# A change to a kernel

A Trainium2 kernel in raw Bass. Each change is traced through the code before it is run; then its result is given, and at the end why.

## The inputs

From the reference program:

~~~python
D_MODEL = 1024
BATCH = 1
SEQ = 2048
DEPTH = 2
DEC_BATCH = 8
DEC_SEQ = 16
PAST_LEN = 128
CHUNK = 64
N_PAST_CHUNKS = 8
PAST_BAND = N_PAST_CHUNKS * CHUNK
BAND = (N_PAST_CHUNKS + 1) * CHUNK
MIX_WIDTH = 3 * D_MODEL // 4
X_WIDTH = D_MODEL // 4
D_INNER = MIX_WIDTH + X_WIDTH
HD_A = 64
H_A = MIX_WIDTH // HD_A
REL_CLIP = 128
DK_B = 128
DV_B = 128
H_B = MIX_WIDTH // DK_B
H_X = 4
HD_X = X_WIDTH // H_X
N_MEM = 256
N_MIXERS = 2
N_A = (DEPTH + 1) // 2
N_B = DEPTH // 2
D_PROJ = 3 * MIX_WIDTH + X_WIDTH + D_INNER
EPS = 1e-6
NEG = -1e30
F32 = jnp.float32
kernel_name = 'hybrid_streaming_encoder_step'
_drawn_inputs = setup_inputs
def setup_inputs(seed: int = 0) -> dict:
    key = jax.random.key(seed)
    ks = jax.random.split(key, 18)
    band_len = min(PAST_BAND, PAST_LEN)
    def nrm(k, shape, s=1.0):
        return s * jax.random.normal(k, shape, F32)
    return {
        'x_prompt': nrm(ks[0], (BATCH, SEQ, D_MODEL)),
        'x_sample': nrm(ks[1], (DEC_BATCH, DEC_SEQ, D_MODEL)),
        'cache_a_k': nrm(ks[2], (N_A, DEC_BATCH, band_len, H_A, HD_A)),
        'cache_a_v': nrm(ks[3], (N_A, DEC_BATCH, band_len, H_A, HD_A)),
        'state_b': nrm(ks[4], (N_B, DEC_BATCH, H_B, DK_B, DV_B), 0.3),
        'cache_mem_k': nrm(ks[5], (DEPTH, DEC_BATCH, N_MEM, H_X, HD_X)),
        'cache_mem_v': nrm(ks[6], (DEPTH, DEC_BATCH, N_MEM, H_X, HD_X)),
        'mem_prompt': nrm(ks[7], (BATCH, N_MEM, D_MODEL)),
        'ln_g': 1.0 + nrm(ks[8], (DEPTH, D_MODEL), 0.02),
        'w_in': nrm(ks[9], (DEPTH, D_MODEL, D_PROJ), D_MODEL ** -0.5),
        'w_out': nrm(ks[10], (DEPTH, D_INNER, D_MODEL), D_INNER ** -0.5),
        'rel_bias_table': nrm(ks[11], (N_A, H_A, 2 * REL_CLIP + 1), 0.5),
        'lower_bounds': nrm(ks[12], (N_B, MIX_WIDTH)),
        'hgrn_norm_g': 1.0 + nrm(ks[13], (N_B, MIX_WIDTH), 0.02),
        'mem_norm_g': 1.0 + nrm(ks[14], (DEPTH, D_MODEL), 0.02),
        'w_mem_kv': nrm(ks[15], (DEPTH, D_MODEL, 2 * X_WIDTH), D_MODEL ** -0.5),
        'final_g': 1.0 + nrm(ks[16], (D_MODEL,), 0.02),
    }
def setup_inputs(seed=0):
    import zlib
    import numpy as np
    out = dict(_drawn_inputs(seed))
    spreads = {}
    factors = {'hgrn_norm_g': 6.024, 'mem_norm_g': 2.773, 'final_g': 2.858}
    for name, (base, spread) in spreads.items():
        noise = np.random.default_rng([zlib.crc32(name.encode()), seed]).standard_normal(out[name].shape)
        drawn = base * np.exp(spread * noise) if base else spread * noise
        out[name] = __import__('jax').numpy.asarray(drawn.astype(out[name].dtype))
    for name, factor in factors.items():
        out[name] = (out[name] * factor).astype(out[name].dtype)
    return out
~~~

## The kernel

This version passes the check below. Parts that the changes do not touch are left out, as marked.

~~~python
from contextlib import ExitStack
import concourse.bass as bass
from concourse import mybir
F32 = mybir.dt.float32
F32R = mybir.dt.float32r
U32 = mybir.dt.uint32
ALU = mybir.AluOpType
ACT = mybir.ActivationFunctionType
AX_X = mybir.AxisListType.X
P = 128
D = 1024
KD = D // P
SEQ = 2048
NT = SEQ // P
TS = NT
NTOK = SEQ + P
SB, SL = 8, 16
MIX = 768
MG = MIX // P
HA, HD = 12, 64
HX = 4
NMEM = 256
XW = HX * HD
NG = (3 * MIX + XW + D) // P
CHUNK = 64
BAND = 640
# ... lines 27 to 29 left out
BIG = 1e30
GQ, GK, GV, GX, GG = 0, MG, 2 * MG, 3 * MG, 3 * MG + 2
BLOCKS = [(0, 512), (512, 512), (1024, 384), (1408, 384), (1792, 384)]
NBLK = len(BLOCKS)
def wait(eng, sem, value):
    if not (isinstance(value, int) and value <= 0):
        eng.wait_ge(sem, value)
# ... lines 37 to 50 left out
        self.nc, self.held, self.ctx, self._software = nc, [], ExitStack(), software
# ... lines 52 to 56 left out
    def software(self, name):
        return self._software.enter_context(self.nc.semaphore(name))
# ... lines 59 to 62 left out
                def _(pool):
                    for s in self.held:
                        pool.sem_clear(s)
# ... lines 66 to 68 left out
        self.sem, self.loads = sem(name), []
    def issue(self, sp):
        for out, src in self.loads:
            sp.dma_start(out, src).then_inc(self.sem, 16)
    def wait(self, eng):
        eng.wait_ge(self.sem, 16 * len(self.loads))
class Chain:
    def __init__(self, eng, sem):
        self.eng, self.sem, self.n = eng, sem, 0
# ... lines 78 to 81 left out
def hybrid_encoder(nc, x_prompt, x_sample, cache_a_k, cache_a_v, state_b, cache_mem_k, cache_mem_v, mem_prompt,
# ... lines 83 to 86 left out
    with top, nc.allow_non_contiguous_dma(reason="channel vectors onto partitions, and the small bias table"):
        def dram(name, shape):
            return nc.dram_tensor(name, shape, F32, kind="Internal").ap()
        def sb_in(ctx):
            return lambda name, shape, dt=F32: ctx.enter_context(nc.sbuf_tensor(name, shape, dt))
        def sb_far_in(ctx):
            return lambda name, shape, dt=F32: ctx.enter_context(nc.sbuf_tensor(name, shape, dt, side="right"))
        def ps_in(ctx):
            return lambda name, shape, dt=F32: ctx.enter_context(nc.psum_tensor(name, shape, dt))
        software = top.enter_context(ExitStack())
        sb = sb_in(top)
        proj = dram("proj", (NG, P, NTOK))
        kgate = dram("kgate", (MG, P, NTOK))
        x_mid = dram("x_mid", (NT + 1, P, D))
        ext = dram("ext", (HA, P, 768))
        ident = sb("ident", [P, P])
# ... lines 103 to 109 left out
        mem_kT = sb("mem_kT", [P, 2, 2, NMEM])
        mem_v = sb("mem_v", [P, 2, 2, XW])
# ... lines 112 to 132 left out
    ident, g_ln, g_mem, g_hgrn, lb, lb1 = (v[n] for n in ("ident", "g_ln", "g_mem", "g_hgrn", "lb", "lb1"))
    neg_half, seqmask, mem_kT, mem_v, ext = (v[n] for n in ("neg_half", "seqmask", "mem_kT", "mem_v", "ext"))
    mem_k_prompt, mem_v_prompt = v["mem_k_prompt"], v["mem_v_prompt"]
    s_cols, s_tab, s_mem, s_ext, s_out = (sem(f"su_{n}") for n in ("cols", "tab", "mem", "ext", "out"))
# ... lines 137 to 139 left out
    s_sq, s_ms, s_rs, s_xn, s_tp, s_ev, s_wg, s_kv, s_kvev, s_kt, s_ktev, s_lbx, s_lbe = (
        sem(f"su_{n}") for n in ("sq", "ms", "rs", "xn", "tp", "ev", "wg", "kv", "kvev", "kt", "ktev", "lbx", "lbe"))
    with ExitStack() as ctx:
        sb, ps = sb_in(ctx), ps_in(ctx)
# ... lines 144 to 149 left out
        rs = sb("rs", [P, 2])
# ... lines 151 to 158 left out
        TP = [ps(f"suTP{i}", [P, 512]) for i in range(4)]
# ... lines 160 to 279 left out
    s_sq, s_ms, s_rs, s_xn, s_tp, s_hi, s_lo = (sem(f"nt{l}_{n}") for n in ("sq", "ms", "rs", "xn", "tp", "hi", "lo"))
    with ExitStack() as ctx:
        sb, ps = sb_in(ctx), ps_in(ctx)
        xt = [sb(f"nt{l}_x{i}", [P, D]) for i in range(4)]
# ... lines 284 to 287 left out
        rs = sb(f"nt{l}_rs", [P, 4])
        TP = [[ps(f"nt{l}_tp{i}{h}", [P, 512]) for h in range(2)] for i in range(2)]
# ... lines 290 to 297 left out
            def _(sp):
                def body(t, p):
                    wait(sp, s_xn, t - 3)
                    sp.dma_start(xt[p][:], x_of(t)).then_inc(s_in[p], 16)
                tiles(sp, body)
                ahead.issue(sp)
# ... lines 304 to 321 left out
            def _(pool):
                def body(t, p):
                    pool.wait_ge(s_ms, t + 1)
                    wait(pool, s_xn, t - 3)
                    nc.gpsimd.tensor_tensor(rs[:, p:p + 1], ms[:, p:p + 1], neg_half[:, 0:1], ALU.pow).then_inc(s_rs, 1)
                tiles(pool, body)
# ... lines 328 to 353 left out
            def _(pe):
                def body(t, p):
                    pe.wait_ge(s_xn, t + 1)
                    wait(pe, s_lo, t * 2 - 2)
                    for k in range(KD):
                        ins = nc.tensor.transpose(TP[p % 2][k // 4][:, (k % 4) * P:(k % 4 + 1) * P],
                                                  xn[p % 2][:, k * P:(k + 1) * P], ident[:])
                        if k % 4 == 3:
                            ins.then_inc(s_tp, 1)
                tiles(pe, body)
# ... lines 364 to 369 left out
    plain, gate, forget = "plain", "gate", "forget"
# ... lines 371 to 376 left out
        sb, ps = sb_in(ctx), ps_in(ctx)
# ... lines 378 to 386 left out
            def _(pool):
                def body(i, _):
                    wait(pool, s_wg, i * 2)
                    pool.dma_start(wraw[:], w_pairs[i]).then_inc(s_w, 16)
                sweep(pool, 1, NG // 2, 1, body)
# ... lines 392 to 407 left out
                def high(c, p):
                    act.wait_ge(s_wg, c + 1)
                    wait(act, s_mm, (c - 1) * NBLK)
                    nc.scalar.copy(wh[p][:], wg[:]).then_inc(s_wh, 1)
# ... lines 412 to 436 left out
                def low(c, p):
                    wait(dve, s_w, (c - p) * 8)
                    wait(dve, s_wl, c)
                    nc.vector.tensor_tensor(wg[:], wraw[:, :, p * P:(p + 1) * P],
                                            g_ln[:, l].unsqueeze(2).to_broadcast([P, KD, P]), ALU.mult).then_inc(s_wg, 1)
                    dve.wait_ge(s_wh, c + 1)
                    nc.vector.tensor_tensor(wl[p][:], wg[:], wh[p][:].bitcast(F32), ALU.subtract).then_inc(s_wl, 1)
# ... lines 444 to 485 left out
    s_tp, s_ev = sem("ko_tp"), sem("ko_ev")
    jobs = [(g, t) for t in range(NT - 4, NT + 1) for g in (GK, GV)]
    with ExitStack() as ctx:
        sb, ps = sb_in(ctx), ps_in(ctx)
        src = [sb(f"ko_src{i}", [P, MG, P]) for i in range(2)]
        dst = [sb(f"ko_dst{i}", [P, MIX]) for i in range(2)]
        TP = [[ps(f"ko_tp{i}{h}", [P, 512]) for h in range(2)] for i in range(2)]
        with nc.Block() as block:
            @block.sync
            def _(sp):
                for n, (g, t) in enumerate(jobs):
                    wait(sp, s_tp, n - 1)
                    sp.dma_start(src[n % 2][:], proj[g:g + MG, :, t * P:(t + 1) * P].rearrange("g p n -> p g n")
                                 ).then_inc(s_in[n % 2], 16)
                    if n == len(jobs) - 4:
                        ahead.issue(sp)
            @block.gpsimd
            def _(pool):
                for n, (g, t) in enumerate(jobs):
                    pool.wait_ge(s_ev, 2 * n + 2)
                    if t == TS:
                        out = (a_k_sample if g == GK else a_v_sample)[0].rearrange("b s h d -> (b s) (h d)")
                    else:
                        r = (t - (NT - 4)) * P
                        out = (a_k_prompt if g == GK else a_v_prompt)[0, 0, r:r + P].rearrange("p h d -> p (h d)")
                    pool.dma_start(out, dst[n % 2][:]).then_inc(s_out[n % 2], 16)
                for i in range(2):
                    pool.wait_ge(s_out[i], 16 * (len(jobs) // 2))
            @block.tensor
            def _(pe):
                for n in range(len(jobs)):
                    pe.wait_ge(s_in[n % 2], 16 * (n // 2 + 1))
                    wait(pe, s_ev, 2 * n - 2)
                    for g in range(MG):
                        ins = nc.tensor.transpose(TP[n % 2][g // 3][:, (g % 3) * P:(g % 3 + 1) * P], src[n % 2][:, g], ident[:])
                    ins.then_inc(s_tp, 1)
            @block.vector
            def _(dve):
                for n in range(len(jobs)):
                    dve.wait_ge(s_tp, n + 1)
                    wait(dve, s_out[n % 2], 16 * (n // 2))
                    for h in range(2):
                        nc.vector.tensor_copy(dst[n % 2][:, h * 384:(h + 1) * 384], TP[n % 2][h][:, 0:384]).then_inc(s_ev, 1)
class Unit:
    def __init__(self, col, tiles, split, score, bias, pv, heads=(0,), at=None):
        self.col, self.tiles, self.split, self.score, self.bias, self.pv = col, tiles, split, score, bias, pv
        self.width = tiles * P
        self.heads = heads
        self.at = at
# ... lines 535 to 537 left out
    for cols, rows, q, k in unit.score:
        ins = nc.tensor.matmul(sc[rows, cols], q, k, start=True, stop=True)
# ... lines 540 to 546 left out
    src = sc if unit.bias is None else se
    w = unit.width // len(unit.heads)
    for i, h in enumerate(unit.heads):
        ins = nc.scalar.activation(se[:, i * w:(i + 1) * w], src[:, i * w:(i + 1) * w], ACT.Exp, bias=minimum[:, i:i + 1],
                                   scale=-1.0, accum_out=total[:, h:h + 1])
# ... lines 552 to 554 left out
        at = tp_cols(unit, i)
        ins = nc.tensor.transpose(tp[:, at:at + P], se[:, i * P:(i + 1) * P], ident[:])
# ... lines 557 to 576 left out
    for n, (rows, i, cols, val) in enumerate(unit.pv):
        col = unit.col + head(i) * HD
        ins = nc.tensor.matmul(ob[rows, col:col + HD], pt[:, i * P + cols.start:i * P + cols.stop], val,
                               start=first[sum_of(rows, i)] == n, stop=last[sum_of(rows, i)] == n)
# ... lines 581 to 586 left out
        g, po = h // 2, HD * (h % 2)
# ... lines 588 to 592 left out
def sample_attention(nc, name, sem, sb_in, ps_in, ident, units_of, loads, o_s, bias_width, ahead, extra=None, later=None,
                     side=None):
    s_ld, s_tp, s_eva, s_evd, s_sc, s_min, s_exp, s_pv, s_rs, s_bias = (
        sem(f"{name}_{n}") for n in ("ld", "tp", "eva", "evd", "sc", "min", "exp", "pv", "rs", "bias"))
    with ExitStack() as ctx:
        sb, ps = sb_in(ctx), ps_in(ctx)
        bufs, dmas, turns = loads(sb)
        se = [sb(f"{name}_se{i}", [P, bias_width]) for i in range(2)]
        pt = [sb(f"{name}_pt{i}", [P, bias_width]) for i in range(2)]
        mn = sb(f"{name}_mn", [P, 16])
        tot = sb(f"{name}_tot", [P, 16])
        rs = sb(f"{name}_rs", [P, 16])
        SC = [ps(f"{name}_SC{i}", [P, 1024]) for i in range(2)]
        TP = ps(f"{name}_TP", [P, 1024])
        OB = ps(f"{name}_OB", [P, 1024])
        units = units_of(bufs)
        U, NR = len(units), len(turns)
# ... lines 610 to 612 left out
            def _(sp):
                for out, src in dmas:
                    sp.dma_start(out, src).then_inc(s_ld, 16)
                if later:
                    later.issue(sp)
                if side:
                    side.sync(sp)
            @block.gpsimd
            def _(pool):
                if side:
                    side.gpsimd(pool)
# ... lines 624 to 633 left out
                def scores(u):
                    wait(pe, s_exp, u - 1)
                    unit_scores(nc, units[u], SC[u % 2]).then_inc(s_sc, 1)
                def values(u):
                    pe.wait_ge(s_eva, NR + u + 1)
                    pe.wait_ge(s_evd, NR + u + 1)
                    unit_pv(nc, units[u], pt[u % 2], OB).then_inc(s_pv, 1)
# ... lines 641 to 657 left out
                def low_min(u):
                    dve.wait_ge(s_sc, u + 1)
                    unit_min(nc, units[u], SC[u % 2], se[u % 2], mn[:, u:u + 1]).then_inc(s_min, 1)
# ... lines 661 to 689 left out
                def exp(u):
                    act.wait_ge(s_min, u + 1)
                    unit_exp(nc, units[u], SC[u % 2], se[u % 2], mn[:, u:u + 1], tot[:, u:u + 1]).then_inc(s_exp, 1)
# ... lines 693 to 706 left out
    score, pv = [], []
    n = tiles - (1 if new is not None else 0)
    for half in range(2):
        rows = slice(64 * half, 64 * half + 64)
        for at in range(0, n * P, 512):
# ... lines 712 to 714 left out
    for half in range(2):
        rows = slice(64 * half, 64 * half + 64)
# ... lines 717 to 729 left out
        rows = slice(b * SL, (b + 1) * SL)
# ... lines 731 to 734 left out
def sample_band(nc, sem, sb_in, ps_in, v, o_s, ahead, later):
    ident, proj, seqmask = v["ident"], v["proj"], v["seqmask"]
# ... lines 737 to 739 left out
    def loads(sb):
# ... lines 741 to 744 left out
        bias = sb("sa_bias", [P, HA, 5 * P])
# ... lines 746 to 752 left out
    def units_of(bufs):
        kT, vals, knew, vnew, q, tb, tn, bias, off, offn = bufs
        return [halves(h, HD * (h % 2), h // 2, q, kT, knew, vals, vnew, 5, 3, bias[:, h], h * HD) for h in range(HA)]
    def extra(bufs, dve, s_bias):
        kT, vals, knew, vnew, q, tb, tn, bias, off, offn = bufs
# ... lines 758 to 775 left out
def sample_cross(nc, l, sem, sb_in, ps_in, v, o_s, ahead, side):
    ident, proj, seqmask = v["ident"], v["proj"], v["seqmask"]
    raw, vals = ahead.raw, ahead.vals
    name = f"sx{l}"
    def loads(sb):
# ... lines 781 to 783 left out
        bias = sb(f"{name}_bias", [P, 4, 2 * P])
# ... lines 785 to 789 left out
    def units_of(bufs):
        kT, vals, q, off, bias = bufs
        flat = bias[:].rearrange("p b n -> p (b n)")
        return [halves(h, HD * (h % 2), h // 2, q, kT, None, vals, None, 8, 4, flat, MIX + h * HD) for h in range(HX)]
    def extra(bufs, dve, s_bias):
        kT, vals, q, off, bias = bufs
# ... lines 796 to 800 left out
def sample_hgrn(nc, sem, sb_in, ps_in, v, o_s, later):
    ident, proj, seqmask, neg_half = v["ident"], v["proj"], v["seqmask"], v["neg_half"]
    tok = slice(SEQ, NTOK)
    LEVELS = 5
    s_ld, s_st, s_tp, s_ev, s_lv, s_cp, s_qz, s_o, s_kz, s_kv, s_s, s_oc, s_sq, s_ms, s_rs, s_out, c_pool, c_dve = (
        sem(f"sh_{n}") for n in ("ld", "st", "tp", "ev", "lv", "cp", "qz", "o", "kz", "kv", "s", "oc", "sq", "ms", "rs",
                                 "out", "cpool", "cdve"))
    with ExitStack() as ctx:
        sb, ps = sb_in(ctx), ps_in(ctx)
# ... lines 810 to 820 left out
        ssq, ms, rs = (sb(f"sh_{n}", [P, MG]) for n in ("ssq", "ms", "rs"))
        SC = [ps(f"sh_SC{i}", [P, 1024]) for i in range(2)]
        TP = ps("sh_TP", [P, 1024])
        OB = ps("sh_OB", [P, 1024])
        with nc.Block() as block:
# ... lines 826 to 869 left out
            def _(act):
                act.wait_ge(s_oc, 1)
                nc.scalar.activation(sq[:], o_s[:, 0:MIX], ACT.Square).then_inc(s_sq, 1)
            @block.vector
            def _(dve):
# ... lines 875 to 878 left out
                for m in (1, 2, 4, 8):
# ... lines 880 to 882 left out
                    tot = two(tm[m], 1)
# ... lines 884 to 890 left out
                dve.wait_ge(s_tp, 1)
                nc.vector.tensor_copy(inat[:].rearrange("p (c n) -> p c n", n=384),
                                      TP[:].rearrange("p (c n) -> p c n", n=512)[:, :, 0:384]).then_inc(s_ev, 1)
                for i in range(LEVELS):
                    dve.wait_ge(s_lv, i + 1)
                    nc.vector.copy_predicated(am[:].rearrange("p (c n) -> p c n", n=P),
                                              masks[:, i:i + 1].bitcast(U32).to_broadcast([P, MG, P]),
                                              SC[i % 2][:, 0:MIX].rearrange("p (h n) -> p h n", n=P)).then_inc(s_cp, 1)
                    dve.wait_ge(s_cp, i + 1)
                dve.wait_ge(s_tp, 2)
                nc.vector.tensor_copy(knat[:].rearrange("p (c n) -> p c n", n=384),
                                      TP[:].rearrange("p (c n) -> p c n", n=512)[:, :, 0:384]).then_inc(s_ev, 1)
                dve.wait_ge(s_ev, 2)
                dve.wait_ge(s_st, 16 * MG)
                for h in range(MG):
# ... lines 906 to 910 left out
                    nc.vector.tensor_tensor(kz[h % 2][:], knat[:, hs].unsqueeze(1).to_broadcast([P, SB, P]),
                                            seqmask[:].unsqueeze(2).to_broadcast([P, SB, P]), ALU.mult).then_inc(s_kz, 1)
# ... lines 913 to 916 left out
                nc.vector.tensor_copy(o_s[:, 512:MIX], OB[:, 512:MIX]).then_inc(s_oc, 1)
                dve.wait_ge(s_sq, 1)
                link(nc.vector.tensor_reduce(ssq[:], sq[:].rearrange("p (h d) -> p h d", d=P), AX_X, ALU.add))
                nc.vector.tensor_scalar(ms[:], ssq[:], 1.0 / P, EPS, ALU.mult, ALU.add).then_inc(s_ms, 1)
                dve.wait_ge(s_rs, 1)
# ... lines 922 to 925 left out
            def _(pe):
                def turn(src):
                    for g in range(MG):
                        at = (g % 3) * P + 512 * (g // 3)
                        ins = nc.tensor.transpose(TP[:, at:at + P], src[:, g * P:(g + 1) * P], ident[:])
                    ins.then_inc(s_tp, 1)
# ... lines 932 to 958 left out
class SplitOutWeights:
    BUFS = 4
    def __init__(self, nc, l, sem, sb, v, woh, wol, bias):
        self.nc, self.l, self.v, self.woh, self.wol, self.bias = nc, l, v, woh, wol, bias
        self.s_in = [sem(f"wo{l}_in{i}") for i in range(self.BUFS)]
        self.s_h, self.s_l, self.s_b = sem(f"wo{l}_h"), sem(f"wo{l}_l"), sem(f"wo{l}_b")
        self.raw = [sb(f"wo{l}_raw{i}", [P, D]) for i in range(self.BUFS)]
    def sync(self, sp):
        for k in range(KD):
            wait(sp, self.s_l, k - self.BUFS + 1)
            sp.dma_start(self.raw[k % self.BUFS][:], self.v["w_out"][self.l, k * P:(k + 1) * P]
                         ).then_inc(self.s_in[k % self.BUFS], 16)
            if k == self.BUFS - 1 and self.bias is not None:
                sp.dma_start(self.bias[:], bass.AP(self.v["ext"].tensor, P - 1, [[767, P], [P * 768, HA], [1, BAND]])
                             ).then_inc(self.s_b, 16)
    def gpsimd(self, pool):
        if self.bias is not None:
            pool.wait_ge(self.s_b, 16)
    def rows(self, u):
        for k in range(KD // HX * u, KD // HX * (u + 1)):
            yield k, self.v["g_hgrn"][:, k:k + 1] if self.l == 1 and k < MG else 1.0
    def scalar(self, act, u):
        for k, g in self.rows(u):
            act.wait_ge(self.s_in[k % self.BUFS], 16 * (k // self.BUFS + 1))
            self.nc.scalar.activation(self.woh[:, k], self.raw[k % self.BUFS][:], ACT.Copy, scale=g).then_inc(self.s_h, 1)
    def vector(self, dve, u):
        for k, g in self.rows(u):
            dve.wait_ge(self.s_h, k + 1)
            self.nc.vector.scalar_tensor_tensor(out=self.wol[:, k], in0=self.raw[k % self.BUFS][:], scalar=g,
                                                in1=self.woh[:, k].bitcast(F32), op0=ALU.mult, op1=ALU.subtract
                                                ).then_inc(self.s_l, 1)
def mix(nc, l, software, sb_in, ps_in, v):
    with ExitStack() as ctx:
        sb = sb_in(ctx)
        o_s = sb(f"o_s{l}", [P, D])
        woh = wol = bias = None
        with ExitStack() as outer:
            sem_l = outer.enter_context(Semaphores(nc, software))
            cross = cross_loads(l, sem_l, v["sb_far_in"](outer), v)
            with ExitStack() as inner:
                if l == 0:
                    band = band_loads(sem_l, sb_in(inner), v)
                    keys_out(nc, sem_l, sb_in, ps_in, v["ident"], v["proj"], v["a_k_prompt"], v["a_v_prompt"],
                             v["a_k_sample"], v["a_v_sample"], band)
                    sample_band(nc, sem_l, sb_in, ps_in, v, o_s, band, cross)
                else:
                    sample_hgrn(nc, sem_l, sb_in, ps_in, v, o_s, cross)
            woh = sb(f"woh{l}", [P, KD, D], F32R)
            wol = sb(f"wol{l}", [P, KD, D], F32R)
            bias = sb("pr_bias", [P, HA, BAND]) if l == 0 else None
# ... lines 1009 to 1015 stand in the diff
    nm = f"pr{l}_"
    U = (HA if band else 0) + 1
    PRE, MID = 1, (0 if band else 1)
    PER_D, PER_A = PRE + 1 + MID + U, PRE + MID + U
    LEVELS = 8
    both = ["tp", "eva", "evd", "sc", "min", "exp", "pv", "rs", "o", "yg", "yh", "yl", "op", "xadd", "ldg"]
    of_layer = (["vc", "kc", "bias"] if band else
                ["out", "ldf", "fsq", "fms", "frs", "fsc", "hst", "hcp", "hv", "ocp", "lv", "cp", "kv", "s", "osq", "oms", "ors", "init"])
    S = {n: sem(nm + n) for n in both + of_layer}
    s_ld = [sem(nm + f"ld{i}") for i in range(2)]
    s_ldk = [sem(nm + f"ldk{i}") for i in range(2 if band else 0)]
    s_ldx = [sem(nm + f"ldx{i}") for i in range(2)]
    s_stx = [sem.software(nm + f"stx{i}") for i in range(2)]
    LOADS = 3 if band else 5
    with ExitStack() as ctx:
        sb, ps = sb_in(ctx), ps_in(ctx)
        xq = [sb(nm + f"xq{i}", [P, 2, P]) for i in range(2)]
        gt = sb(nm + "gate", [P, KD, P])
        xt = [sb(nm + f"x{i}", [P, D]) for i in range(2)]
        se = [sb(nm + f"se{i}", [P, HX * NMEM]) for i in range(min(U, 2))]
        pt = [sb(nm + f"pt{i}", [P, BAND if band else HX * NMEM]) for i in range(min(U, 2))]
        mn = sb(nm + "mn", [P, 16])
        tot = sb(nm + "tot", [P, 16])
        rs = sb(nm + "rs", [P, 16])
        o = sb(nm + "o", [P, D])
        y = sb(nm + "y", [P, D])
        yh = sb(nm + "yh", [P, KD, P], F32R)
        yl = sb(nm + "yl", [P, KD, P], F32R)
        SC = [ps(nm + f"SC{i}", [P, 1024]) for i in range(2)]
        TP = ps(nm + "TP", [P, 1024])
        OB = ps(nm + "OB", [P, 1024])
        tT = sb(nm + "vT", [P, MG, P])
        if band:
            q = [sb(nm + f"q{i}", [P, MG, P]) for i in range(2)]
            kcur, kprev = sb(nm + "kcur", [P, MG, 512]), sb(nm + "kprev", [P, MG, 512])
            vcur, vprev = sb(nm + "vcur", [P, 4, MIX]), sb(nm + "vprev", [P, 4, MIX])
        else:
            qm = {m: sb(nm + f"q{m}", [P, MIX]) for m in (1, 2, 4, 8, 16, 32, 64, 128)}
            km = {m: sb(nm + f"k{m}", [P, MIX]) for m in (2, 4, 8, 16, 32, 64, 128)}
            tm = {m: sb(nm + f"t{m}", [P, MIX // m]) for m in (2, 4, 8, 16, 32, 64, 128)}
            q = [sb(nm + f"q0{i}", [P, MIX]) for i in range(2)]
            k1 = [sb(nm + f"k1{i}", [P, MIX]) for i in range(2)]
            t1 = [sb(nm + f"t1{i}", [P, MIX]) for i in range(2)]
            am = [sb(nm + f"a{i}", [P, MIX]) for i in range(2)]
            masks = sb(nm + "masks", [P, LEVELS, P])
            inat = sb(nm + "inat", [P, MIX])
# ... lines 1062 to 1070 left out
        def units(j, first_block, p):
            out = [cross_unit(xq[p], mem_kT[:, l], mem_v[:, l], HA if band else 0)]
            if band:
# ... lines 1074 to 1077 left out
                for h in range(HA):
                    g, po = h // 2, HD * (h % 2)
                    score, at = [], 0
                    while at < n:
# ... lines 1082 to 1084 left out
                        slot = keys[at][2]
# ... lines 1086 to 1120 left out
        with nc.Block() as block:
            @block.sync
            def _(sp):
                if not band:
                    sp.dma_start(fg[:], bass.AP(v["final_g"].tensor, 0, [[0, P], [1, D]])).then_inc(S["ldf"], 16)
                def cols(g, n, t):
                    return proj[g:g + n, :, bass.ds(t * P, P)].rearrange("g p n -> p g n")
                def body(t, j, b):
                    first = isinstance(b, int)
                    p = j % 2
                    if band:
                        wait(sp, S["sc"], (t - 1) * U)
                        sp.dma_start(xq[p][:], cols(GX, 2, t)).then_inc(s_ld[p], 16)
                        sp.dma_start(q[p][:], cols(GQ, MG, t)).then_inc(s_ld[p], 16)
                    else:
                        wait(sp, S["pv"], t - 1)
# ... lines 1137 to 1188 left out
            def _(pool):
# ... lines 1190 to 1194 left out
                def store(t, p):
                    pool.wait_ge(S["xadd" if band else "out"], t + 1)
                    pool.dma_start(out_of(t), xt[p][:]).then_inc(s_stx[p], 16)
# ... lines 1198 to 1241 left out
            def _(pe):
# ... lines 1243 to 1250 left out
                def project_half(n, c):
                    pe.wait_ge(S["yh"], n * 2 + (c - 1))
                    for low in (False, True):
                        if low:
                            pe.wait_ge(S["yl"], n * 2 + (c - 1))
                        for half in range(2):
                            cols = slice(half * 512, half * 512 + 512)
# ... lines 1258 to 1263 left out
                def body(t, j, b):
# ... lines 1265 to 1268 left out
                    def scores(u):
                        if band:
                            wait(pe, S["exp"], t * U + (u - 1))
                        else:
                            pe.wait_ge(S["cp"], t * 16 + 14)
                        unit_scores(nc, us[u], SC[bank(p, u)]).then_inc(S["sc"], 1)
                    def values(u):
                        pe.wait_ge(S["eva"], a_unit(t, u) + 1)
                        pe.wait_ge(S["evd"], d_unit(t, u) + 1)
                        if u == 0 and has_prev:
                            pe.wait_ge(S["xadd"], t)
                        ins = unit_pv(nc, us[u], pt_of(p, u), OB)
                        if u == U - 1:
                            ins.then_inc(S["pv"], 1)
                    def turn(srcs, n_d, n_a):
                        wait(pe, S["evd"], n_d)
                        wait(pe, S["eva"], n_a)
                        for g in range(MG):
                            at = (g % 3) * P + 512 * (g // 3)
                            ins = nc.tensor.transpose(TP[:, at:at + P], srcs(g), ident[:])
                        ins.then_inc(S["tp"], 1)
# ... lines 1290 to 1408 left out
                def gate(t, sample=False):
                    n = t + 1 if sample else t
                    dve.wait_ge(S["tp"], d_y(t) + (2 if sample else 1))
                    dve.wait_ge(S["ldg"], n * 16)
                    for c in range(2):
                        cs = slice(c * 512, (c + 1) * 512)
                        nc.vector.tensor_tensor(y[:, cs], TP[:, cs], gt[:, 4 * c:4 * c + 4].rearrange("p k n -> p (k n)"),
                                                ALU.mult).then_inc(S["evd" if c else "yg"], 1)
# ... lines 1417 to 1423 left out
                def add(n, p):
                    dve.wait_ge(S["op"], n)
                    dve.wait_ge(s_ldx[p], (n - 1 - p) * 8 + 16)
                    for c in range(2):
                        ins = nc.vector.tensor_tensor(xt[p][:, c * 512:(c + 1) * 512], xt[p][:, c * 512:(c + 1) * 512],
                                                      OB[:, c * 512:(c + 1) * 512], ALU.add)
                    ins.then_inc(S["xadd"], 1)
# ... lines 1431 to 1439 left out
                    def low_min(u):
                        scored = counted(dve, t * U + (u + 1))
                        if band:
                            dve.wait_ge(S["bias"], 1)
                        dve.wait_ge(S["sc"], scored)
                        unit_min(nc, us[u], SC[bank(p, u)], se[bank(p, u)], mn[:, us[u].at]).then_inc(S["min"], 1)
# ... lines 1446 to 1456 left out
                    nc.vector.tensor_copy(dst[:, 384:MIX], TP[:, 512:896]).then_inc(S["evd"], 1)
# ... lines 1458 to 1467 left out
                            unit_evac_high(us[u], nc.vector.tensor_copy, pt_of(p, u), TP).then_inc(S["evd"], 1)
# ... lines 1469 to 1521 left out
                        nc.vector.tensor_copy(knat[:, 384:MIX], TP[:, 512:896]).then_inc(S["evd"], 1)
                        outputs_copy(t)
                        dve.wait_ge(S["tp"], d_unit(t, 0) + 1)
                        unit_evac_high(us[0], nc.vector.tensor_copy, pt[0], TP).then_inc(S["evd"], 1)
# ... lines 1526 to 1549 left out
                def y_high(n, sample=False):
                    act.wait_ge(S["yg"], n)
                    for c in range(2):
                        if c:
                            act.wait_ge(S["evd"], d_y(NT) + 2 if sample else d_y(n) + 1)
                        nc.scalar.copy(yh[:, 4 * c:4 * c + 4].rearrange("p k n -> p (k n)"), y[:, c * 512:(c + 1) * 512]
                                       ).then_inc(S["yh"], 1)
# ... lines 1557 to 1578 left out
                    def exp(u):
                        act.wait_ge(S["min"], t * U + (u + 1))
                        unit_exp(nc, us[u], SC[bank(p, u)], se[bank(p, u)], mn[:, us[u].at], tot[:, us[u].at]
                                 ).then_inc(S["exp"], 1)
# ... lines 1583 to 1638 left out
def kernel(**inputs):
# ... lines 1640 to 1645 left out
    for name in _INS:
        a = _np.ascontiguousarray(inputs[name])
        arrays[f"in_{name}_dram"] = a
        args.append(nc.dram_tensor(f"in_{name}_dram", a.shape, _mybir.dt.from_np(a.dtype), kind="ExternalInput").ap())
    for i, shape in enumerate(_OUTS):
        args.append(nc.dram_tensor(f"out_{i}_dram", shape, F32, kind="ExternalOutput").ap())
# ... lines 1652 to 1654 left out
~~~

## The check

Each version is built for the chip and then run in the instruction-level simulator with its race detector on. The run must end, and the outputs must be finite and agree with the reference within bounds. A version can fail by a data race, a semaphore race, a deadlock, NaN or inf, wrong values, a read of memory that it has not written, or a refusal by the build. The simulator fills memory that was never written with NaN and refuses most reads of bytes that still belong to an earlier tile.

## Change 1, to the kernel above

~~~diff
--- before.py
+++ after.py
@@ -1009,7 +1009,333 @@
             side = SplitOutWeights(nc, l, sem_l, sb_in(outer), v, woh, wol, bias)
             sample_cross(nc, l, sem_l, sb_in, ps_in, v, o_s, cross, side)
         with Semaphores(nc, software) as sem:
-            prompt(nc, l, sem, sb_in, ps_in, v, o_s, woh, wol, bias)
+            (prompt if l else prompt_band)(nc, l, sem, sb_in, ps_in, v, o_s, woh, wol, bias)
+def prompt_band(nc, l, sem, sb_in, ps_in, v, o_s, woh, wol, bias):
+    ident, proj, mem_kT, mem_v = (v[n] for n in ("ident", "proj", "mem_kT", "mem_v"))
+    PAIRS, RING, LOW = KD, 5, 3
+    U_ALL = NT * PAIRS
+    JOBS = NT + 1
+    s_sc, s_min, s_exp, s_rs, s_tp, s_eva, s_evd, s_pv, s_gr = (
+        sem(f"pb_{n}") for n in ("sc", "min", "exp", "rs", "tp", "eva", "evd", "pv", "gr"))
+    s_tv, s_va, s_vd, s_y, s_yh, s_yl, s_op, s_xadd, s_bias, s_ts, s_rb = (
+        sem(f"pb_{n}") for n in ("tv", "va", "vd", "y", "yh", "yl", "op", "xadd", "bias", "ts", "rb"))
+    s_ldq, s_ldk, s_ldv, s_ldg, s_ldx = ([sem(f"pb_{n}{i}") for i in range(2)] for n in ("ldq", "ldk", "ldv", "ldg", "ldx"))
+    s_stx = [sem.software(f"pb_stx{i}") for i in range(2)]
+    with ExitStack() as ctx:
+        sb, ps = sb_in(ctx), ps_in(ctx)
+        q = [sb(f"pb_q{i}", [P, MG, P]) for i in range(2)]
+        xq = [sb(f"pb_xq{i}", [P, 2, P]) for i in range(2)]
+        kring = sb("pb_k", [P, MG, RING * P])
+        vring = sb("pb_v", [P, RING, MIX])
+        tT = sb("pb_vT", [P, MG, P])
+        gt = [sb(f"pb_gate{i}", [P, KD, P]) for i in range(2)]
+        xt = [sb(f"pb_x{i}", [P, D]) for i in range(2)]
+        se = [[sb(f"pb_se{i}{h}", [P, BAND]) for h in range(2)] for i in range(2)]
+        pt = [sb(f"pb_pt{h}", [P, BAND + P]) for h in range(2)]
+        mn = sb("pb_mn", [P, 4])
+        tot = sb("pb_tot", [P, 4])
+        rs = sb("pb_rs", [P, 4])
+        rb = [sb(f"pb_rb{i}", [P, P]) for i in range(2)]
+        y = [sb(f"pb_y{i}", [P, 512]) for i in range(2)]
+        yh = [sb(f"pb_yh{i}", [P, KD, P], F32R) for i in range(2)]
+        yl = [sb(f"pb_yl{i}", [P, KD, P], F32R) for i in range(2)]
+        SC = [ps(f"pb_SC{h}", [P, 1024]) for h in range(2)]
+        TP = ps("pb_TP", [P, 1024])
+        OB = ps("pb_OB", [P, 512])
+        OP = ps("pb_OP", [P, 512])
+        def is_band(p):
+            return p < MG
+        def tiles_of(t, p):
+            return min(t + 1, RING) if is_band(p) else NMEM // P
+        def low_of(n):
+            return min(LOW, (n + 1) // 2)
+        def step(u):
+            return divmod(u, PAIRS)
+        def tile_of(job):
+            return TS if job == 0 else job - 1
+        with nc.Block() as block:
+            @block.sync
+            def _(sp):
+                def cols(g, n, t):
+                    return proj[g:g + n, :, t * P:(t + 1) * P].rearrange("g p n -> p g n")
+                def load_job(j):
+                    wait(sp, s_y, 2 * j - 2)
+                    sp.dma_start(gt[j % 2][:], cols(GG, KD, tile_of(j))).then_inc(s_ldg[j % 2], 16)
+                    wait(sp, s_stx[j % 2], 16 * (j // 2))
+                    sp.dma_start(xt[j % 2][:], v["x_of"](tile_of(j))).then_inc(s_ldx[j % 2], 16)
+                load_job(0)
+                for t in range(NT):
+                    wait(sp, s_sc, 2 * PAIRS * (t - 1))
+                    sp.dma_start(q[t % 2][:], cols(GQ, MG, t)).then_inc(s_ldq[t % 2], 16)
+                    sp.dma_start(xq[t % 2][:], cols(GX, 2, t)).then_inc(s_ldq[t % 2], 16)
+                    wait(sp, s_tv, t)
+                    sp.dma_start(tT[:], cols(GV, MG, t)).then_inc(s_ldv[t % 2], 16)
+                    if t >= RING:
+                        sp.wait_ge(s_sc, 2 * (PAIRS * (t - 1) + MG))
+                    slot = t % RING
+                    sp.dma_start(kring[:, :, slot * P:(slot + 1) * P], cols(GK, MG, t)).then_inc(s_ldk[t % 2], 16)
+                    load_job(t + 1)
+            @block.gpsimd
+            def _(pool):
+                nc.gpsimd.memset(bias[64:P, :, 0:CHUNK], BIG)
+                nc.gpsimd.memset(bias[0:64, :, BAND - CHUNK:], BIG).then_inc(s_bias, 1)
+                def store(job):
+                    pool.wait_ge(s_xadd, 2 * job + 2)
+                    pool.dma_start(v["x_mid"][tile_of(job)], xt[job % 2][:]).then_inc(s_stx[job % 2], 16)
+                def spread(u):
+                    at = 2 * (u % 2)
+                    pool.wait_ge(s_rs, u + 1)
+                    wait(pool, s_tp, 2 * u - 2)
+                    nc.gpsimd.tensor_copy(rb[u % 2][:].rearrange("p (h n) -> p h n", n=HD),
+                                          rs[:, at:at + 2].unsqueeze(2).to_broadcast([P, 2, HD])).then_inc(s_rb, 1)
+                for u in range(U_ALL):
+                    t, p = step(u)
+                    j, n = t + 1, tiles_of(t, p)
+                    spread(u)
+                    if p == 0:
+                        pool.wait_ge(s_ldg[j % 2], 16 * (j // 2 + 1))
+                    pool.wait_ge(s_evd, 2 * u + 2)
+                    nc.gpsimd.tensor_tensor(gt[j % 2][:, p], gt[j % 2][:, p], pt[1][:, n * P:(n + 1) * P], ALU.mult
+                                            ).then_inc(s_gr, 1)
+                    if p == PAIRS - 1:
+                        store(t)
+                store(NT)
+                pool.wait_ge(s_stx[0], 16 * (JOBS - JOBS // 2))
+                pool.wait_ge(s_stx[1], 16 * (JOBS // 2))
+            @block.tensor
+            def _(pe):
+                def scores(u):
+                    t, p = step(u)
+                    if p == 0:
+                        pe.wait_ge(s_ldq[t % 2], 32 * (t // 2 + 1))
+                        pe.wait_ge(s_ldk[t % 2], 16 * (t // 2 + 1))
+                    wait(pe, s_min, 2 * u)
+                    if u and not is_band(step(u - 1)[1]):
+                        pe.wait_ge(s_exp, 2 * u)
+                    pieces = []
+                    if is_band(p):
+                        n, at = tiles_of(t, p), 0
+                        oldest = t + 1 - n
+                        while at < n:
+                            slot = (oldest + at) % RING
+                            size = min(2, n - at, RING - slot, 4 - at if at < 4 else 2)
+                            pieces.append((at, size, slot))
+                            at += size
+                    for h in range(2):
+                        po = HD * h
+                        if not is_band(p):
+                            ins = nc.tensor.matmul(SC[h][:, 0:NMEM], xq[t % 2][po:po + HD, p - MG],
+                                                   mem_kT[po:po + HD, l, p - MG], start=True, stop=True)
+                            ins.then_inc(s_sc, 1)
+                    for i, (at, size, slot) in enumerate(pieces):
+                        for h in range(2):
+                            po = HD * h
+                            ins = nc.tensor.matmul(SC[h][:, at * P:(at + size) * P], q[t % 2][po:po + HD, p],
+                                                   kring[po:po + HD, p, slot * P:(slot + size) * P], start=True, stop=True)
+                            if i == len(pieces) - 1:
+                                ins.then_inc(s_sc, 1)
+                def turn(u, h):
+                    t, p = step(u)
+                    n = tiles_of(t, p)
+                    low = low_of(n)
+                    done = 2 * u + h
+                    pe.wait_ge(s_exp, done + 1)
+                    if h:
+                        pe.wait_ge(s_rb, u + 1)
+                    wait(pe, s_eva, done)
+                    wait(pe, s_evd, done)
+                    if p == 0 and h == 0:
+                        pe.wait_ge(s_va, t + 1)
+                        pe.wait_ge(s_vd, t + 1)
+                    for i in range(n):
+                        at = i * P if i < low else 512 + (i - low) * P
+                        ins = nc.tensor.transpose(TP[:, at:at + P], se[u % 2][h][:, i * P:(i + 1) * P], ident[:])
+                    if h:
+                        at = 512 + (n - low) * P
+                        ins = nc.tensor.transpose(TP[:, at:at + P], rb[u % 2][:], ident[:])
+                    ins.then_inc(s_tp, 1)
+                def values(u):
+                    t, p = step(u)
+                    n = tiles_of(t, p)
+                    pe.wait_ge(s_eva, 2 * u + 2)
+                    pe.wait_ge(s_evd, 2 * u + 2)
+                    if p % 4 == 0:
+                        pe.wait_ge(s_y, 2 * (t + 1) + p // 4)
+                    slot = slice(p % 4 * P, (p % 4 + 1) * P)
+                    for i in range(n):
+                        for h in range(2):
+                            rows = slice(HD * h, HD * h + HD)
+                            if is_band(p):
+                                val = vring[:, (t + 1 - n + i) % RING, (2 * p + h) * HD:(2 * p + h + 1) * HD]
+                            else:
+                                c = 2 * (p - MG) + h
+                                val = mem_v[:, l, i, c * HD:(c + 1) * HD]
+                            ins = nc.tensor.matmul(OB[rows, slot], val, pt[h][:, i * P:(i + 1) * P],
+                                                   start=(i == 0), stop=(i == n - 1))
+                    ins.then_inc(s_pv, 1)
+                def turn_values(t):
+                    pe.wait_ge(s_ldv[t % 2], 16 * (t // 2 + 1))
+                    wait(pe, s_eva, 2 * (PAIRS * (t - 1) + MG + 1))
+                    wait(pe, s_evd, 2 * (PAIRS * (t - 1) + MG + 1))
+                    for g in range(MG):
+                        at = (g % 3) * P + 512 * (g // 3)
+                        ins = nc.tensor.transpose(TP[:, at:at + P], tT[:, g], ident[:])
+                    ins.then_inc(s_tv, 1)
+                def project(job, c):
+                    half, k = divmod(c, KD)
+                    if k == 0:
+                        wait(pe, s_xadd, 2 * job + half)
+                    if k % 4 == 0:
+                        pe.wait_ge(s_yh, 2 * job + k // 4 + 1)
+                        pe.wait_ge(s_yl, 2 * job + k // 4 + 1)
+                    cs = slice(half * 512, half * 512 + 512)
+                    nc.tensor.matmul(OP[:], yh[job % 2][:, k], woh[:, k, cs], start=(k == 0), stop=False)
+                    nc.tensor.matmul(OP[:], yh[job % 2][:, k], wol[:, k, cs], start=False, stop=False)
+                    ins = nc.tensor.matmul(OP[:], yl[job % 2][:, k], woh[:, k, cs], start=False, stop=(k == KD - 1))
+                    if k == KD - 1:
+                        ins.then_inc(s_op, 1)
+                for k in range(KD):
+                    ins = nc.tensor.transpose(TP[:, k * P:(k + 1) * P], o_s[:, k * P:(k + 1) * P], ident[:])
+                ins.then_inc(s_ts, 1)
+                scores(0)
+                pe.wait_ge(s_y, 2)
+                turn_values(0)
+                for u in range(U_ALL):
+                    t, p = step(u)
+                    if u + 1 < U_ALL:
+                        scores(u + 1)
+                    turn(u, 0)
+                    project(t, 2 * p)
+                    turn(u, 1)
+                    project(t, 2 * p + 1)
+                    values(u)
+                    if p == MG and t + 1 < NT:
+                        turn_values(t + 1)
+                for c in range(2 * KD):
+                    project(NT, c)
+            @block.vector
+            def _(dve):
+                def low_min(u, h):
+                    t, p = step(u)
+                    at = 2 * (u % 2) + h
+                    dve.wait_ge(s_sc, 2 * u + h + 1)
+                    if is_band(p):
+                        n = tiles_of(t, p)
+                        nc.vector.tensor_tensor_reduce(se[u % 2][h][:, 0:n * P], SC[h][:, 0:n * P],
+                                                       bias[:, 2 * p + h, (RING - n) * P:], 1.0, 3e38, ALU.add, ALU.min,
+                                                       mn[:, at:at + 1]).then_inc(s_min, 1)
+                    else:
+                        nc.vector.tensor_reduce(mn[:, at:at + 1], SC[h][:, 0:NMEM], AX_X, ALU.min).then_inc(s_min, 1)
+                def inverse(u):
+                    at = 2 * (u % 2)
+                    dve.wait_ge(s_exp, 2 * u + 2)
+                    nc.vector.reciprocal(rs[:, at:at + 2], tot[:, at:at + 2]).then_inc(s_rs, 1)
+                def high(u, h):
+                    t, p = step(u)
+                    n = tiles_of(t, p)
+                    low = low_of(n)
+                    dve.wait_ge(s_tp, 2 * u + h + 1)
+                    if h:
+                        wait(dve, s_gr, u)
+                    width = (n - low + h) * P
+                    if width:
+                        ins = nc.vector.tensor_copy(pt[h][:, low * P:low * P + width], TP[:, 512:512 + width])
+                    else:
+                        ins = nc.vector.memset(pt[h][:, BAND:BAND + 1], 0.0)
+                    ins.then_inc(s_evd, 1)
+                def values_high(t):
+                    dve.wait_ge(s_tv, t + 1)
+                    nc.vector.tensor_copy(vring[:, t % RING, 384:MIX], TP[:, 512:896]).then_inc(s_vd, 1)
+                def gate(job, b, src):
+                    wait(dve, s_yh, 2 * job + b - 1)
+                    nc.vector.tensor_tensor(y[b][:], src, gt[job % 2][:, 4 * b:4 * b + 4].rearrange("p k n -> p (k n)"), ALU.mult
+                                            ).then_inc(s_y, 1)
+                def low_part(job, b):
+                    dve.wait_ge(s_yh, 2 * job + b + 1)
+                    nc.vector.tensor_tensor(yl[job % 2][:, 4 * b:4 * b + 4].rearrange("p k n -> p (k n)"), y[b][:],
+                                            yh[job % 2][:, 4 * b:4 * b + 4].bitcast(F32).rearrange("p k n -> p (k n)"),
+                                            ALU.subtract).then_inc(s_yl, 1)
+                def add(job, half):
+                    dve.wait_ge(s_op, 2 * job + half + 1)
+                    dve.wait_ge(s_ldx[job % 2], 16 * (job // 2 + 1))
+                    cs = slice(half * 512, half * 512 + 512)
+                    nc.vector.tensor_tensor(xt[job % 2][:, cs], xt[job % 2][:, cs], OP[:], ALU.add).then_inc(s_xadd, 1)
+                dve.wait_ge(s_ts, 1)
+                dve.wait_ge(s_ldg[0], 16)
+                for b in range(2):
+                    gate(0, b, TP[:, 512 * b:512 * b + 512])
+                dve.wait_ge(s_bias, 1)
+                low_min(0, 0)
+                low_min(0, 1)
+                for b in range(2):
+                    low_part(0, b)
+                values_high(0)
+                for u in range(U_ALL):
+                    t, p = step(u)
+                    if u + 1 < U_ALL:
+                        low_min(u + 1, 0)
+                    inverse(u)
+                    high(u, 0)
+                    if p % 4 == 0 and u:
+                        low_part(t if p == 0 else t + 1, 1 - p // 4)
+                    if u + 1 < U_ALL:
+                        low_min(u + 1, 1)
+                    high(u, 1)
+                    if p % 4 == 3:
+                        add(t, p // 4)
+                        dve.wait_ge(s_pv, u + 1)
+                        dve.wait_ge(s_gr, u + 1)
+                        gate(t + 1, p // 4, OB[:])
+                    if p == MG and t + 1 < NT:
+                        values_high(t + 1)
+                low_part(NT, 1)
+                add(NT, 0)
+                add(NT, 1)
+            @block.scalar
+            def _(act):
+                def exp(u, h):
+                    t, p = step(u)
+                    at = 2 * (u % 2) + h
+                    act.wait_ge(s_min, 2 * u + h + 1)
+                    if u >= 2:
+                        act.wait_ge(s_rs, u - 1)
+                    if is_band(p):
+                        src, dst = se[u % 2][h][:, 0:tiles_of(t, p) * P], se[u % 2][h][:, 0:tiles_of(t, p) * P]
+                    else:
+                        src, dst = SC[h][:, 0:NMEM], se[u % 2][h][:, 0:NMEM]
+                    nc.scalar.activation(dst, src, ACT.Exp, bias=mn[:, at:at + 1], scale=-1.0,
+                                         accum_out=tot[:, at:at + 1]).then_inc(s_exp, 1)
+                def low(u, h):
+                    t, p = step(u)
+                    at = low_of(tiles_of(t, p)) * P
+                    act.wait_ge(s_tp, 2 * u + h + 1)
+                    nc.scalar.copy(pt[h][:, 0:at], TP[:, 0:at]).then_inc(s_eva, 1)
+                def values_low(t):
+                    act.wait_ge(s_tv, t + 1)
+                    nc.scalar.copy(vring[:, t % RING, 0:384], TP[:, 0:384]).then_inc(s_va, 1)
+                def y_high(job, b):
+                    act.wait_ge(s_y, 2 * job + b + 1)
+                    if job >= 2:
+                        act.wait_ge(s_op, 2 * job - 2)
+                    nc.scalar.copy(yh[job % 2][:, 4 * b:4 * b + 4].rearrange("p k n -> p (k n)"), y[b][:]).then_inc(s_yh, 1)
+                y_high(0, 0)
+                y_high(0, 1)
+                exp(0, 0)
+                exp(0, 1)
+                values_low(0)
+                for u in range(U_ALL):
+                    t, p = step(u)
+                    low(u, 0)
+                    if p % 4 == 0 and u:
+                        y_high(t if p == 0 else t + 1, 1 - p // 4)
+                    if u + 1 < U_ALL:
+                        exp(u + 1, 0)
+                    low(u, 1)
+                    if u + 1 < U_ALL:
+                        exp(u + 1, 1)
+                    if p == MG and t + 1 < NT:
+                        values_low(t + 1)
+                y_high(NT, 1)
 def prompt(nc, l, sem, sb_in, ps_in, v, o_s, woh, wol, bias):
     ident, proj, mem_kT, mem_v, neg_half = (v[n] for n in ("ident", "proj", "mem_kT", "mem_v", "neg_half"))
     band = l == 0
~~~

### Trace

1. The diff has two parts.
   - The call site: layer 0 now runs `prompt_band`; layer 1 keeps `prompt`.
   - The new function: SBUF `q`, `xq`, `kring`, `vring` (5 slots), `tT`, `gt`, `xt`, `se`, `pt`, `rb`, `y`, `yh`, `yl`. PSUM: `SC` two tensors of two banks, `TP` two banks, `OB` and `OP` one bank each. There are 20 single semaphores, five pairs and two software ones, and five engine programs.

2. Space. PSUM is 4+2+1+1 = 8 banks, exactly all. SBUF per partition: q 6144, xq 2048, rings 15360+15360, tT 3072, gt 8192, xt 8192, se 10240, pt 6144, rb 1024, y 4096, yh and yl 16384, about 96 KB. The printed buffers of the band form of `prompt` come to about 102 KB, so nothing grows.

3. Loads on sync. `load_job(j)` waits `s_y` 2j-2, which covers the gates of jobs 0..j-2, so `gt[j % 2]` is free. `s_stx[j % 2]` at 16*(j//2) covers the earlier store from that `xt`. For t=5 the ring slot is 0; the wait is `s_sc` 2*(32+6)=76, the scores of tile 4's last band pair, which are the last to read key tile 0. `tT` waits `s_tv` t. The load side closes.

4. Start. PE transposes `o_s` into all of TP and increments `s_ts`. DVE gates job 0 from TP, giving `s_y`=2, and PE has `pe.wait_ge(s_y, 2)` before `turn_values(0)`. `values_low(0)` and `values_high(0)` then read TP. `turn(0,0)` has p=0, h=0 and waits `s_va` 1 and `s_vd` 1. The first use of TP is ordered.

5. SC. `scores(u+1)` waits `s_min` 2(u+1), so both minima of u are finished. Cross pairs are read by ACT straight from SC, and the extra `s_exp` 2(u+1) wait covers that. Pieces for n=5 stop at column 512 through `4 - at`, so no matmul crosses a bank.

6. `se`, `mn`, `tot`, `rs`. `low_min(u+1,h)` rewrites `se` of u-1 after DVE passed `s_tp` in `high(u-1,h)`. `mn` is free because `inverse(u-1)` waited `s_exp` 2u. `tot` is guarded by `s_rs` u-1. `rs` of parity u was read by `spread(u-2)`; `high(u-2,1)` waited on `s_tp`, which PE raised after `s_rb` u-1. All hold.

7. `pt[1]`: could ACT overwrite the reciprocal that Pool reads? After p=7, n=2, Pool reads columns 256:384; the next unit at t≥4 has low=3 and ACT writes 0:384, an overlap. ACT's `low(u,1)` waits `s_tp` 2u+2, which follows `s_rb` u+1, raised by `spread(u)`, behind the multiply of u-1 in Pool's queue. Each core works through its share in order, so completion of `spread(u)` covers the multiply. DVE has `wait(dve, s_gr, u)`. PE's reads of unit u-1 precede `turn(u,0)`; matmuls complete in program order, as the Trainium skill's TensorE page says. Closed.

8. OB, OP, gates. `values` at p=0 waits `s_y` 2(t+1), at p=4 one more; those are the readers of OB. The two heads write rows 0:64 and 64:128, different quadrants, so interleaved `start` flags do not clear each other. OP waits `s_xadd` 2*job+half. `y_high(job,·)` waits `s_op` 2*job-2, the last reader of `yh[job % 2]`. At p=3 `add(t,0)` needs `project(t,7)`, issued before `values`. No cycle appears.

9. TP in mid-tile. Is the value evacuation protected from the next turn? Take t=0, u=6 (p=6=MG). PE ends the trip with `turn_values(1)`: waits `s_eva` 14 and `s_evd` 14, transposes into TP[:,0:384] and TP[:,512:896], and raises `s_tv` to 2. ACT's `values_low(1)` and DVE's `values_high(1)` wait for that, then read those columns and raise `s_va` and `s_vd` to 2.

10. PE's next trip is u=7, p=7. `scores(8)` waits q and k loads of tile 1, `s_min` 16 and `s_exp` 16.
    - `low_min(7,0)` and `low_min(7,1)` both stand in DVE's trip u=6, before `values_high(1)`.
    - `exp(7,0)` and `exp(7,1)` both stand in ACT's trip u=6, before `values_low(1)`.
    - The q and k loads of tile 1 on sync wait `s_sc` 0 and `s_tv` 1, nothing of `s_va` or `s_vd`.

11. Then `turn(7,0)`: done=14, waits `s_exp` 15, `s_eva` 14, `s_evd` 14. The 14th `s_eva` comes from `low(6,1)` and the 14th `s_evd` from `high(6,1)`, both ahead of the value copies. The line that would cover them is inside `if p == 0 and h == 0:`; p is 7, so it is skipped. With n=2, low=1 the transposes write TP[:,0:128] and TP[:,512:640]. Those are columns that ACT and DVE are still to read.

12. Does anything else intervene? Between `turn_values(1)` and `turn(7,0)` PE has only `scores(8)`. `project` comes after `turn(7,0)`. The waits on `s_va` 2 and `s_vd` 2 first come at `turn(8,0)`, a unit too late. So PE writes both banks of TP unordered against an ACT read and a DVE read. It is the same bank and quadrants, and the Trainium skill's PSUM page calls such overlap a collision. It recurs in every tile with t+1<16. The copies of 384 columns begin only once `s_tv` rises, while PE has just a few matmuls ahead, so overlap is also plausible in time.

13. Remaining places. `width` is zero only for n=1, h=0, where the memset touches the spare column 640 of `pt[0]`. The bias masks are raised through the second memset's `s_bias`, after the first in the same queue, and DVE waits 1. The exact signature of `tensor_tensor_reduce` cannot be compared, since the lines of `unit_min` are left out.

14. Weighing. The missing order on TP at u=6 to u=7 exists on every schedule, and nothing found earlier fails. Wrong attention values would be a consequence, but the detector meets the unordered PSUM accesses first. The forecast is a data race on `pb_TP` between the p=7 transposes and the value copies.

Verdict before the run: it fails with a data race (chance of passing: 5 in 100).

### Result

The version failed with a data race.

~~~text
PsumBankConflict: PSUM bank conflict (core 0): DVE READ(pb_TP) and the earlier PE WRITE(pb_TP) both use PSUM bank 5, partitions 0-31, and nothing orders them: the earlier instruction is PE instruction #4141 and engine DVE is only synchronized with PE instructions through #4137.
Prior Instruction I-4717 :  PE Matmult out=[dt.float32@pb_TP_set+512:[[1024, 128], [1, 128]]] in=[dt.float32@ident_set:[[128, 128], [1, 128]], dt.float32@pb_se10_set+128:[[640, 128], [1, 128]]] start_tensor_calc=True stop_tensor_calc=True is_transpose=True tile_size=(128, 128) tile_position=(0, 0)  update:S[pb_tp]++1
Current Instruction I-9824 : DVE TensorCopy wait:S[pb_tv]>=2 out=[dt.float32@pb_v_set+1152:[[3840, 128], [1, 384]]] in=[dt.float32@pb_TP_set+512:[[1024, 128], [1, 384]]]  update:S[pb_vd]++1
~~~

## Trying a fix

Step 11 found it. PE Matmult #4141, which ends in `update:S[pb_tp]++1`, is the last transpose of `turn(7, 0)`, from `pb_se10`; DVE's TensorCopy at `pb_tv` >= 2 is `values_high(1)`. The p=7 turn must wait for both value copies, `s_va` and `s_vd`.

~~~diff
--- before.py
+++ after.py
@@ -1145,7 +1145,8 @@
                     wait(pe, s_eva, done)
                     wait(pe, s_evd, done)
-                    if p == 0 and h == 0:
-                        pe.wait_ge(s_va, t + 1)
-                        pe.wait_ge(s_vd, t + 1)
+                    if p in (0, MG + 1) and h == 0:
+                        turned = min(t + 1 + p // (MG + 1), NT)
+                        pe.wait_ge(s_va, turned)
+                        pe.wait_ge(s_vd, turned)
                     for i in range(n):
                         at = i * P if i < low else 512 + (i - low) * P
~~~

At p=7 the count becomes t+2, capped at 16 for the last tile, so both copies precede the next transposes into TP. The risk is a cycle: the copies need `low(6,1)`, `high(6,1)` and the minima and exponentials of unit 7, whose scores PE issued a trip earlier, so none appears. Recounting OB, OP, SC and the rings shows no second race, though values or left-out lines could still hide a fault. Chance of passing: 84 in 100.

The patched version passed the check.

The pass confirms the cause, and the patch cures it: the p=7 turn now waits for both value copies. The `s_va` half, which no run tested alone, rests on the code. The repeated waits at later p=0 units and in the last tile are already met and add no order. What is given up is the overlap of those transposes with the copies. No further place needs mending, and the patched version was not run on a chip.

## Why change 1 failed

The deciding rule, from the Trainium skill's PSUM page, is that two engines on one bank and quadrant need an order. Before the change DVE's half of the value copy raised `S["evd"]`, a count that the printed `turn` waits on; ACT's half and the counts passed to `turn` are in left-out lines. The change gave the copies `s_vd` and `s_va`, which the `s_eva` and `s_evd` waits do not count. On a chip an overlap could raise `PSUM_COLLISION` and spoil reads, and a late copy would take probabilities for values (not run).

The trace in hindsight. Steps 9 to 12 decided it, and they hold: they name the units, the banks of TP and the missing waits. The gap from #4137 to #4141 is two matmuls of `scores(8)` and two transposes, which agrees with step 12. The ACT half of the race, in TP[:,0:128], is not named by the message; it follows from the code, and the wait on `s_va` closes it. Step 13 left the signature of `tensor_tensor_reduce` open because the lines of `unit_min` are left out. The patched version keeps that call and passes, which settles it for the build and the simulator, not for a run on a chip. The trace named no second fault, and the run showed none.

To carry over. Where a PSUM tile is shared in turn by two kinds of job, find the next write to each of its banks in the producing engine's program order and check that this write is ordered, directly or through other waits, after every read that the previous job makes of that bank in the same quadrants; a wait keyed to a loop index such as `p == 0` can stand a unit too late.
